# A change to a kernel

A Trainium2 kernel in Tile for eight cores. Each change is traced through the code before it is run; then its result is given, and at the end why.

## The inputs

From the reference program:

~~~python
D_MODEL = 1024
BATCH = 1
SEQ = 1024
DEPTH = 1
GRID_W = 64
CTX_LEN = 256
D_MIX = D_MODEL
D_SSM = D_MIX // 2
SSM_HEADDIM = 64
SSM_HEADS = D_SSM // SSM_HEADDIM
SSM_STATE = 128
SSM_GROUPS = 2
SSM_CONV = 5
SSD_CHUNK = 128
XBC_DIM = D_SSM + 2 * SSM_GROUPS * SSM_STATE
D_CONV = D_MIX - D_SSM
CONV_WIDTH = 31
IN_COLS = D_SSM + XBC_DIM + 2 * SSM_HEADS + 2 * D_CONV
PEER_HEADS = 8
PEER_KEY_DIM = 256
N_KEYS = 128
N_EXPERTS = N_KEYS * N_KEYS
PEER_TOPK = 16
PEER_BLOCK = 128
EPS = 1e-6
kernel_name = "hymba_ssd_conformer_peer_dit_layer"
_first_inputs = setup_float32
~~~

The reference program's inputs, by name, type and shape, before any split over the cores:

~~~text
x: bfloat16 [1, 1024, 1024]
c: bfloat16 [1, 1024]
ctx: bfloat16 [1, 256, 1024]
c_ctx: bfloat16 [1024]
ada_w: bfloat16 [1, 1024, 6144]
ada_b: bfloat16 [1, 6144]
norm1_w: bfloat16 [1, 1024]
norm2_w: bfloat16 [1, 1024]
w_in: bfloat16 [1, 1024, 2576]
ssm_conv_w: bfloat16 [1, 5, 1024]
ssm_conv_b: bfloat16 [1, 1024]
ssm_dt_bias: bfloat16 [1, 2, 8]
ssm_a_log: bfloat16 [1, 2, 8]
ssm_d: bfloat16 [1, 8]
ssm_norm_w: bfloat16 [1, 512]
cfm_conv_w: bfloat16 [1, 31, 512]
cfm_conv_b: bfloat16 [1, 512]
cfm_ln_w: bfloat16 [1, 512]
cfm_ln_b: bfloat16 [1, 512]
w_out: bfloat16 [1, 1024, 1024]
peer_wq: bfloat16 [1, 1024, 2048]
peer_subkeys: bfloat16 [1, 8, 2, 128, 128]
peer_u: bfloat16 [1, 16384, 1024]
peer_v: bfloat16 [1, 16384, 1024]
final_norm_w: bfloat16 [1024]
~~~

## The kernel

This version passes the check below. Parts that the changes do not touch are left out, as marked.

~~~python
import numpy as np
import ml_dtypes
import concourse.bass as bass
import concourse.tile as tile
from concourse import mybir
BF = mybir.dt.bfloat16
F32 = mybir.dt.float32
I32 = mybir.dt.int32
AF = mybir.ActivationFunctionType
OP = mybir.AluOpType
AX = mybir.AxisListType
RG = [list(range(8))]
CAND = [16 // (a + 1) for a in range(8)]
NC = 50
def input_shard_spec():
    ax = ("core_a", "core_b", "hbm")
    return {
        "peer_u": (None, ax, None),
        "peer_v": (None, ax, None),
    }
def _tables():
    i = np.arange(128)
# ... lines 23 to 45 left out
def kernel(tc, ins, outs):
    nc = tc.nc
    V, S, G, PE, SP = nc.vector, nc.scalar, nc.gpsimd, nc.tensor, nc.sync
    UNQ = nc.scalar
# ... lines 50 to 57 left out
    with es:
        C = es.enter_context(tc.sbuf_pool(name="const", bufs=1))
        PS = es.enter_context(tc.psum_pool(name="ps", bufs=1))
        P = es.enter_context(tc.sbuf_pool(name="persist", bufs=1))
        def bank(shape, dtype=F32, name="bank", tag="b"):
            return PS.tile(shape, dtype, name=name, tag=tag, bufs=4 if tag == "b" else 2)
        def mm(o, l, r, start, stop):
            PE.matmul(o, l, r, start=start, stop=stop)
        segs, cur = {}, [None, 0]
        def seg(name):
            ins_ = nc.cur_bb.bb.instructions
            if cur[0] is not None:
                segs.setdefault(cur[0], []).extend(ins_[cur[1]:])
            cur[0], cur[1] = name, len(ins_)
        def order(eng, *names, ready=False):
            et = eng.engine
            skip = () if ready else tc._collective_ready_signals
            ls = [[i for i in segs[n] if i.engine == et and i.name not in skip] for n in names]
            ls = [x for x in ls if x]
            for a, b in zip(ls, ls[1:]):
                for i in b:
                    for k in a:
                        tc.add_manual_dep(i, k.name, mybir.DependencyInfo(mybir.DependencyClass.NoSync, mybir.DependencyReason.DATA),
                                          reason="order")
        uid = [0]
        def rsqrt(s0, s1, r, eps):
            uid[0] += 1
            u = uid[0]
            v, y, t = (W.tile([128, 1], F32, name=f"r{c}{u}", tag=f"r{c}1") for c in "vyt")
            V.tensor_scalar(v[r], s0, s1, eps, OP.add, OP.add)
            V.tensor_scalar(y[r].bitcast(I32), v[r].bitcast(I32), -0.5, float(0x5F3759DF), OP.mult, OP.add)
            for _ in range(2):
                V.tensor_tensor(t[r], y[r], y[r], OP.mult)
                V.scalar_tensor_tensor(t[r], t[r], -0.5, v[r], OP.mult, OP.mult)
                V.scalar_tensor_tensor(y[r], t[r], 1.5, y[r], OP.add, OP.mult)
            return y
        cb = C.tile([128, 4, 128], BF, name="cb")
        ci = C.tile([128, 180], I32, name="ci")
        cc = C.tile([128, 16], F32, name="cc")
        ident, iota_b, mskF, mskB = cb[:, 0, :], cb[:, 1, :], cb[:, 2, :], cb[:, 3, :]
        xt = P.tile([128, 1024], BF, name="xt")
        skT = P.tile([128, 16, 128], BF, name="skT")
        xo = P.tile([128, 1024], F32, name="xo")
        g2b = P.tile([128, 1024], BF, name="g2b")
        fwb = P.tile([128, 1024], BF, name="fwb")
        h2T = P.tile([128, 8, 128], BF, name="h2T")
        uvb = P.tile([128, 16384], BF, name="uvb")
        big = P.tile([128, 24576], BF, name="big")
        t16 = P.tile([128, 8192], BF, name="t16")
# ... lines 107 to 109 left out
        w_z, w_c, hcT = k3(big[:, 16512:20608]), k3(big[:, 20608:22144]), k3(big[:, 22144:24192])
        wq = k3(big[:, 0:16384])
        adaU, adaR = k3(uvb[:, 0:2048]), k3(uvb[:, 2048:6144])
        ctx = [uvb[:, 6144 + q * 1024:7168 + q * 1024] for q in range(2)]
# ... lines 114 to 117 left out
        M = mx.enter_context(tc.sbuf_pool(name="mixer", bufs=1))
        W = mx.enter_context(tc.sbuf_pool(name="work", bufs=2))
        xw = M.tile([128, 2, 512], BF, name="xw")
        xd = M.tile([128, 2, 512], BF, name="xd")
        ST = M.tile([128, 2, 8, 128], BF, name="ST")
        sc0 = M.tile([128, 128], BF, name="sc0")
        sN = M.tile([128, 128], BF, name="sN")
        sA = M.tile([128, 128], BF, name="sA")
        sB = M.tile([128, 128], BF, name="sB")
        sC = M.tile([17, 256], BF, name="sC")
        sH = M.tile([31, 256], BF, name="sH")
        sD = M.tile([16, 128], BF, name="sD")
        V.memset(sD[:], 0.0)
        act0 = M.tile([1, 2], F32, name="act0")
        V.memset(act0[:], 0.0)
        S.activation(act0[:, 1:2], act0[:, 0:1], AF.Tanh)
        xh = W.tile([4, 1024], BF, name="xh", tag="xn", bufs=2)
        rowb = xo[:].bitcast(BF)[0:1, 0:1728]
        srow = M.tile([1, 40], BF, name="srow")
        w_out = M.tile([128, 8, 1024], BF, name="w_out")
# ... lines 138 to 165 left out
        smT = C.tile([128, 50], F32, name="smT")
        ctT = C.tile([128, 18], F32, name="ctT")
        hp = tc.high_priority(offset=9000)
        hp.__enter__()
        pt = bank([128, 1024], BF)
        PE.transpose(pt[:, 0:18], sc0[0:18, :], cb[0:18, 0, 0:18])
        V.tensor_copy(ctT[:], pt[:, 0:18])
        th = W.tile([128, 16], F32, name="th_c")
        sc2 = C.tile([128, 2, 8], BF, name="sc2")
        S.activation(th[:], ctT[:, 0:16], AF.Tanh, scale=0.5)
        V.scalar_tensor_tensor(sc2[:].rearrange("p a b -> p (a b)"), th[:], 1.0, ctT[:, 0:16], OP.add, OP.mult)
        pa = bank([128, 512], name="pada")
# ... lines 178 to 180 left out
        modm = C.tile([128, 2, 2], F32, name="modm")
        moda = C.tile([128, 8, 4], F32, name="moda")
# ... lines 183 to 195 left out
        pt = bank([128, 1024], BF)
        PE.transpose(pt[:, 0:12], sN[0:12, :], cb[0:12, 0, 0:12])
        n1T = C.tile([128, 12], F32, name="n1T")
        V.tensor_copy(n1T[:], pt[:, 0:12])
        def prs(o, ss, eps, V=V):
            p, n = o.shape
            v = W.tile([128, 2], F32, name="pv_", bufs=3)
            V.tensor_scalar(v[0:p, 0:n], ss, eps, None, OP.add)
            quake(o, v[0:p, 0:n], V)
        mh = C.tile([128, 2], F32, name="mh")
        G.memset(mh[:], -0.5)
        def grs(o, ss, eps):
            p, n = o.shape
            v = W.tile([128, 2], F32, name="pv_", bufs=3)
            G.tensor_scalar(v[0:p, 0:n], ss, eps, None, OP.add)
            G.tensor_tensor(o, v[0:p, 0:n], mh[0:p, 0:n], OP.pow)
        def quake(o, v, V=V):
            p, n = o.shape
            t = W.tile([128, 2], F32, name="pt_", bufs=3)[0:p, 0:n]
# ... lines 215 to 224 left out
        ssx = C.tile([128, 8], F32, name="ssx")
        rsx = C.tile([128, 8], F32, name="rsx")
        xn = W.tile([128, 1024], BF, name="xn", tag="xn", bufs=2)
        junk = W.tile([128, 1024], BF, name="junk", bufs=1)
# ... lines 229 to 231 left out
        seg(None)
        seg("xn")
        V.tensor_scalar(xn[:], xt[:], rsx[:, 0:1], 32.0, OP.mult, OP.mult)
        seg("px")
        pxs = [bank([128, 4, 128], BF, name="px") for _ in range(2)]
        for k in range(8):
            PE.transpose(pxs[k // 4][:, k % 4, :], xn[:, k * 128:(k + 1) * 128], ident)
        seg("sqh")
        junk = W.tile([128, 1024], BF, name="junk", bufs=1)
        S.activation(junk[0:4], xh[:], AF.Square, accum_out=ssx[0:4, 1:2])
# ... lines 242 to 246 left out
        xnh = W.tile([4, 1024], BF, name="xnh", tag="xn", bufs=2)
        seg("xnhv")
        V.tensor_scalar(xnh[:], xh[:], rsx[0:4, 1:2], 32.0, OP.mult, OP.mult)
        seg(None)
        ph = bank([128, 8, 4], BF, name="ph")
        for k in range(8):
            PE.transpose(ph[:, k, :], xnh[:, k * 128:(k + 1) * 128], cb[0:4, 0, 0:4])
        for q in range(2):
            junk = W.tile([128, 1024], BF, name="junk", bufs=1)
# ... lines 256 to 259 left out
        cvT = C.tile([128, 112], F32, name="cvT")
        pt = bank([128, 1024], BF, tag="v")
        PE.transpose(pt[:, 0:40], sB[0:40, :], cb[0:40, 0, 0:40])
        V.tensor_scalar(cvT[:, 0:40], pt[:, 0:40], 0.5, None, OP.mult)
        for j in range(8):
            seg("dgx%d" % j)
            for k in range(5):
                w1 = cvT[:, k * 8 + j:k * 8 + j + 1]
                if k % 3 == 1:
                    S.activation(dgx[:, j, k], ident, AF.Copy, scale=w1)
                else:
                    V.tensor_scalar(dgx[:, j, k], ident, w1, None, OP.mult)
        seg("bk")
        pt = bank([128, 1024], BF, tag="u")
        for j in range(2):
            PE.transpose(pt[:, j * 32:j * 32 + 31], sH[:, j * 128:(j + 1) * 128], cb[0:31, 0, 0:31])
        V.tensor_scalar(cvT[:, 40:102].rearrange("p (j k) -> p j k", j=2), pt[:, 0:64].rearrange("p (j k) -> p j k", j=2)[:, :, 0:31], 0.5, None, OP.mult)
        pt = bank([128, 1024], BF, tag="u")
        PE.transpose(pt[:, 0:10], sD[0:10, :], cb[0:10, 0, 0:10])
        V.tensor_scalar(cvT[:, 102:112], pt[:, 0:10], 0.5, None, OP.mult)
        dgc = M.tile([128, 2, 5, 128], BF, name="dgc")
        vvT = C.tile([128, 34], F32, name="vvT")
        pt = bank([128, 1024], BF, tag="u")
        for j in range(2):
            PE.transpose(pt[:, j * 32:j * 32 + 17], sC[:, j * 128:(j + 1) * 128], cb[0:17, 0, 0:17])
        V.tensor_scalar(vvT[:].rearrange("p (j k) -> p j k", j=2), pt[:, 0:64].rearrange("p (j k) -> p j k", j=2)[:, :, 0:17], 0.5, None, OP.mult)
        seg(None)
        hlf2 = C.tile([1, 128], BF, name="hlf2")
        one1 = C.tile([35, 128], BF, name="one1")
        hlf1 = C.tile([1, 128], BF, name="hlf1")
        V.memset(hlf1[:], 0.5)
        V.memset(one1[:], 1.0)
        cf = C.tile([128, 5, 128], F32, name="cf")
        triF, triB, sGT, sLT, ones32 = (cf[:, q, :] for q in range(5))
        neg = C.tile([128, 2, 128], BF, name="neg")
# ... lines 295 to 301 left out
        zp = M.tile([128, 2, 18, 64], BF, name="uva")
        V.memset(zp[:, :, 0], 0.0)
        V.memset(zp[:, :, 17], 0.0)
        uph = M.tile([128, 2, 2, 94], BF, name="uph")
        V.memset(uph[:], 0.0)
        xcT = M.tile([128, 2, 260], BF, name="xcT")
        V.memset(xcT[:, :, 0:2], 0.0)
        V.memset(xcT[:, :, 258:260], 0.0)
        pr = bank([128, 512], name="prow")
        mm(pr[:, 0:40], one1[0:1], srow[:], True, True)
        abc = C.tile([128, 16], F32, name="abc")
        dbc = C.tile([128, 8], F32, name="dbc")
        S.activation(abc[:], pr[:, 16:32], AF.Exp)
        V.tensor_scalar(abc[:], abc[:], -1.0, None, OP.mult)
        V.tensor_copy(dbc[:], pr[:, 32:40])
        ws1 = C.tile([128, 2, 8], F32, name="ws1")
        hp = tc.high_priority(offset=6000)
        hp.__enter__()
        for c in range(2):
            V.scalar_tensor_tensor(ws1[:, c], mod[:, 8:16, c], 1.0, n1T[:, 0:8], OP.add, OP.mult)
        hp.__exit__(None, None, None)
        gm, gm2 = moda[0:1, 0, 0:1], moda[0:1, 0, 0:2]
        G.tensor_copy(w_c[0:1, 0, 0:192:128], gm2)
        G.tensor_copy(adaR[0:1, 0, 0:1], gm)
        G.tensor_copy(w_g[0:1, 0:8:4, 0], gm2)
        SP.dma_start(w_c[:, :, 0:128], wv[:, :, bass.ds(grp * 128 + 1024, 128)])
        SP.dma_start(w_c[:, :, 128:192], wv[:, :, bass.ds(pid * 64 + 512, 64)])
        uns = [W.tile([128, 1024], BF, name="un", bufs=3) for _ in range(3)]
        for un in uns:
            G.tensor_copy(un[0:1, 0:1], gm)
        SP.dma_start(sA[0:8], rows(ins["norm2_w"][0]))
        SP.dma_start(sA[8:12], rows(ins["cfm_ln_w"][0]))
        SP.dma_start(sA[12:16], rows(ins["cfm_ln_b"][0]))
        SP.dma_start(sA[16:20], rows(ins["ssm_norm_w"][0]))
        SP.dma_start(rowb[:, 1024:1536], ins["cfm_conv_b"][:])
        for q in range(2):
            SP.dma_start(w_g[:, q * 4:q * 4 + 4], wv[:, q * 4:q * 4 + 4, 1552:2576])
        SP.dma_start(adaR, aw[:, :, bass.ds(pid * 512 + 2048, 512)])
        SP.dma_start(w_z, wv[:, :, 0:512])
        for e in range(3):
            SP.dma_start(uns[e][:], ins["peer_u"][0, e * 128:(e + 1) * 128, :])
        SP.dma_start(ci[:], d_i[:])
        def diags(dst, src, lo, hi, n):
            for o in range(lo, hi, n):
                m = min(n, hi - o)
                G.tensor_tensor(dst[:, o:o + m], ident.unsqueeze(1).to_broadcast([128, m, 128]),
                                src[:, o:o + m].unsqueeze(2).to_broadcast([128, m, 128]), OP.mult)
        dgc2 = dgc[:].rearrange("p a b c -> p (a b) c")
        G.tensor_copy(dgc2[0:1, 0:10, 0], moda[0:1].rearrange("p r i -> p (r i)")[:, 0:10])
        G.tensor_copy(dgh[0:1, 0:40:8, 0], moda[0:1].rearrange("p r i -> p (r i)")[:, 0:5])
        diags(dgc2, cvT[:, 102:112], 0, 10, 10)
        seg("dgh0")
        diags(dgh, cvT[:, 40:102], 0, 16, 8)
        seg("dgh1")
        diags(dgh, cvT[:, 40:102], 16, 40, 8)
# ... lines 357 to 360 left out
        hT = M.tile([128, 8, 132], BF, name="hT")
        seg('hT')
        for k in range(8):
            if k < 4:
                V.tensor_scalar(hT[:, k, 2:130], pxs[0][:, k], ws1[:, 0, k:k + 1], mod[:, k, 0:1], OP.mult, OP.add)
            else:
                S.activation(hT[:, k, 2:130], pxs[1][:, k - 4], AF.Identity, bias=mod[:, k, 0:1], scale=ws1[:, 0, k:k + 1])
        hh = W.tile([128, 8, 4], F32, name="hh", bufs=1)
        V.tensor_tensor(hh[:], ph[:], ws1[:, 0].unsqueeze(2).to_broadcast([128, 8, 4]), OP.mult)
        V.tensor_tensor(hh[:], hh[:], mod[:, 0:8, 0:1].to_broadcast([128, 8, 4]), OP.add)
        V.tensor_scalar(hT[:, :, 0:2], hh[:, :, 0:2], cc[:, 0:1], None, OP.mult)
        V.tensor_scalar(hT[:, :, 130:132], hh[:, :, 2:4], cc[:, 1:2], None, OP.mult)
        seg(None)
        hp.__exit__(None, None, None)
# ... lines 375 to 377 left out
        for q in range(2):
            seg("xc")
            if q == 0:
                V.scalar_tensor_tensor(rsx[:, 4:6], ws1[:, 0, 0:2], 0.0, rsx[:, 2:4], OP.mult, OP.add)
            xc = W.tile([128, 1024], BF, name="xc", tag="xn", bufs=2)
            V.tensor_scalar(xc[:], ctx[q], rsx[:, 4 + q:5 + q], 32.0, OP.mult, OP.mult)
            seg("pc")
            pc = bank([128, 8, 128], BF, name="pc", tag="u")
            for k in range(8):
                PE.transpose(pc[:, k, :], xc[:, k * 128:(k + 1) * 128], ident)
            seg(None)
            pcx.append(pc)
# ... lines 390 to 393 left out
        g1b = M.tile([128, 1024], BF, name="g1b")
        modf = C.tile([128, 16], BF, name="modf")
# ... lines 396 to 398 left out
        def softplus(o, ps, n):
            ab_ = W.tile([128, 32], F32, name="spa")
            u = W.tile([128, 32], F32, name="spu")
            y = W.tile([128, 32], F32, name="spy")
            e = W.tile([128, 32], F32, name="spe")
            f = W.tile([128, 32], F32, name="spf")
            ab_, u, y, e, f = (t[:, 0:n] for t in (ab_, u, y, e, f))
            S.activation(ab_, ps, AF.Abs)
            S.activation(u, ab_, AF.Exp, scale=-1.0)
            V.tensor_scalar(y, u, 0.1146439, -0.40841664, OP.mult, OP.add)
            V.tensor_tensor(y, y, u, OP.mult)
# ... lines 410 to 419 left out
        for k in range(8):
            mm(pd[:, 0:16], hT[:, k, 2:130], w_x[:, k, 1024:1040], False, k == 7)
        xbT = M.tile([128, 8, 132], BF, name="xbT")
        for j0 in (0, 3, 6):
# ... lines 424 to 426 left out
            for kh, j in [(kh, j) for kh in range(2) for j in range(n)]:
                for k in range(kh * 4, kh * 4 + 4):
                    c0 = (j0 + j) * 128
                    mm(pb[:, j * 132:(j + 1) * 132], w_x[:, k, c0:c0 + 128], hT[:, k, :],
                       k == 0 and j == 0, k == 7 and j == n - 1)
            seg(None)
            o = xbT[:, j0:j0 + n, :].rearrange("p a b -> p (a b)")
            (S.copy if j0 == 3 else V.tensor_copy)(o, pb[:, 0:n * 132])
            if j0 == 0:
                dt = C.tile([128, 16], F32, name="dt")
                ac = C.tile([128, 16], F32, name="ac")
                softplus(dt[:], pd[:, 0:16], 16)
                V.tensor_tensor(ac[:], dt[:], abc[:], OP.mult)
                pk = bank([128, 512], name="pcum", tag="v")
                mm(pk[:, 0:8], triF, ac[:, 0:8], True, True)
                mm(pk[:, 8:16], triB, ac[:, 8:16], True, True)
                mm(pk[:, 16:32], ones32, ac[:], True, True)
                acum = C.tile([128, 32], F32, name="acum")
                nac = C.tile([128, 16], F32, name="nac")
                V.tensor_copy(acum[:], pk[:, 0:32])
                V.tensor_scalar(nac[:], acum[:, 0:16], -1.0, None, OP.mult)
                stm = M.tile([128, 8, 132], BF, name="stm")
                ets = C.tile([128, 16], F32, name="ets")
                eac = C.tile([128, 16], F32, name="eac")
                wst = C.tile([128, 16], F32, name="wst")
                t3 = W.tile([128, 16], F32, name="t3", bufs=1)
# ... lines 453 to 457 left out
        def silu2(o, ps, n, tag="th512"):
            t = W.tile([128, 384 if tag == "thc" else 512], F32, name="ths", tag=tag, bufs=1 if tag == "thc" else 2)
            S.activation(t[:, 0:n], ps, AF.Tanh)
            V.scalar_tensor_tensor(o, t[:, 0:n], 1.0, ps, OP.add, OP.mult)
        def conv_t(src, j0, nj, t0, o):
            p = bank([128, 512], name="pcv")
            mm(p[:, 0:nj * 128], hlf1[:], rowb[:, j0 * 128:(j0 + nj) * 128], True, False)
            for j in range(nj):
                for k in range(5):
                    mm(p[:, j * 128:(j + 1) * 128], src[:, j0 + j, t0 + k:t0 + k + 128], dgx[:, j0 + j, k], False, j == nj - 1 and k == 4)
            silu2(o, p[:, 0:nj * 128], nj * 128)
        xs = M.tile([128, 512], BF, name="xs")
        Bn = M.tile([128, 256], BF, name="Bn")
        BCT = M.tile([128, 4, 128], BF, name="BCT")
        conv_t(xbT, 4, 2, 0, Bn[:])
        conv_t(xbT, 0, 4, 0, xs[:])
        def hb(ap):
            return ap.unsqueeze(2).to_broadcast([128, 8, 64])
# ... lines 476 to 484 left out
        wo = ins["w_out"][0].rearrange("(k p) c -> p k c", p=128)
        seg("wol")
        V.tensor_copy(w_out[0:1, 0:8:4, 0], stm[0:1, 0, 0:2])
        SP.dma_start(w_out[:, 0:4], wo[:, 0:4])
        SP.dma_start(w_out[:, 4:8], wo[:, 4:8])
        seg(None)
        sk = M.tile([128, 16, 128], BF, name="sk")
        rcv = M.tile([128, 8, 132], BF, name="rcv")
        with tc.collective(replica_groups=RG, shared_outs=[rcv[:]], sems=1, stream="c3") as c3:
            n3 = c3.remote_dma_broadcast_einops(rcv[:], stm[:], remote_sem=c3.sems[0], rearrange="R p S f -> S p R f")
            c3.wait_inc(c3.sems[0], n3, acquire=[rcv[:]])
        rw = xo[:].bitcast(BF)[32:35, 0:2048].rearrange("p (h f) -> p h f", h=8)
        pcr = bank([128, 512], name="pcr", tag="v")
        mm(pcr[0:8, 0:128], ac[:, 0:8], triF, True, True)
        mm(pcr[0:8, 128:256], ac[:, 8:16], triB, True, True)
        cr = fwb[:].bitcast(F32)[0:8, 0:256]
        cqs = [sC[0:8], sH[0:8], fwb[0:8, 512:768]]
        S.copy(cr, pcr[0:8, 0:256])
        for i in range(3):
            cq = cqs[i]
            G.tensor_copy(cq, cr)
            if i < 2:
                G.tensor_tensor(cr, cr, cq, OP.subtract)
            seg("rw")
            SP.dma_start(rw[i:i + 1], cq)
            seg(None)
        pt = bank([128, 1024], BF, tag="u")
        PE.transpose(pt[:, 0:20], sA[0:20, :], cb[0:20, 0, 0:20])
        V.tensor_copy(smT[:, 0:8], pt[:, 0:8])
        lnh = C.tile([128, 12], F32, name="lnh")
        V.tensor_scalar(lnh[:], pt[:, 8:20], 0.5, None, OP.mult)
        catT = M.tile([128, 8, 128], BF, name="catT")
        hp = tc.high_priority(offset=3000)
        hp.__enter__()
        for q in range(2):
            for k in range(8):
# ... lines 521 to 523 left out
                else:
                    S.activation(o, pcx[q][:, k], AF.Identity, bias=mod[:, k, 1:2], scale=ws1[:, 1, k:k + 1])
        pd = bank([128, 512], name="pdc", tag="v")
        for q in range(2):
# ... lines 528 to 531 left out
        dtc = C.tile([128, 2, 16], F32, name="dtc")
        acc = C.tile([128, 2, 16], F32, name="acc")
        softplus(dtc[:].rearrange("p a b -> p (a b)"), pd[:, 0:32], 32)
        V.tensor_tensor(acc[:], dtc[:], abc[:].unsqueeze(1).to_broadcast([128, 2, 16]), OP.mult)
        pk = bank([128, 512], name="pcumc", tag="v")
        mm(pk[:, 0:8], sGT, acc[:, 0, 0:8], True, False)
# ... lines 538 to 542 left out
        wsc = C.tile([128, 4, 8], F32, name="wsc")
        wc = C.tile([128, 4], F32, name="wc")
# ... lines 545 to 552 left out
        hp.__enter__()
        seg('ctx2')
        pxc = bank([128, 2, 256], name="pxc")
        for j, m in ((0, 128), (1, 64)):
# ... lines 557 to 567 left out
        xbc = M.tile([128, 2, 192], BF, name="xbc")
# ... lines 569 to 571 left out
        xwc = M.tile([128, 2, 2, 64], BF, name="xwc")
# ... lines 573 to 575 left out
        snd = M.tile([128, 8, 2, 64], BF, name="snd")
# ... lines 577 to 590 left out
        modn = C.tile([128, 4, 2], F32, name="modn")
        modb = C.tile([128, 8, 8], F32, name="modb")
# ... lines 593 to 601 left out
        pgb = bank([128, 512], name="pgb", tag="u")
        seg("glu")
        for pg, base in ((pgb, 512), (pga, 0)):
            for j in (2, 3, 0, 1):
                for k in range(8):
                    mm(pg[:, j * 128:(j + 1) * 128], w_g[:, k, base + j * 128:base + (j + 1) * 128], hT[:, k, 2:130], k == 0, k == 7)
        seg(None)
        thg = W.tile([128, 512], F32, name="thg", tag="thg", bufs=1)
        um = M.tile([128, 2, 128], BF, name="um")
        seg('um')
        S.activation(thg[:], pgb[:], AF.Tanh, scale=0.5)
        V.scalar_tensor_tensor(um[:].rearrange("p a t -> p (a t)"), thg[:, 256:512], 1.0, pga[:, 256:512], OP.add, OP.mult)
        seg(None)
        seg("c2")
        with tc.collective(replica_groups=RG, shared_outs=[zp[:]], sems=1, stream="c2") as c2:
            n2 = c2.remote_dma_broadcast_einops(zp[:, :, 1:17, :].rearrange("p k r c -> p k (r c)"), um[:],
                                                remote_sem=c2.sems[0], repeat="R p k t -> S p k (R t)")
            c2.wait_inc(c2.sems[0], n2, acquire=[zp[:]])
        seg(None)
        hp.__exit__(None, None, None)
        for j in range(2):
            V.scalar_tensor_tensor(uph[:, j, :, 15:79], thg[:, j * 128:(j + 1) * 128].rearrange("p (r c) -> p r c", c=64), 1.0,
                                   pga[:, j * 128:(j + 1) * 128].rearrange("p (r c) -> p r c", c=64), OP.add, OP.mult)
        seg("modf")
        modr = modb[:].rearrange("p r (i c) -> p (r i) c", c=2)
        V.tensor_copy(modf[:, 0:8], modr[:, 0:8, 0])
        V.tensor_copy(modf[:, 8:16], modr[:, 24:32, 0])
        seg(None)
        seg("g1b")
        for w, dst in ((0, g1b),):
            for q in range(2):
                p = bank([128, 512], name="pgb2", tag="u")
                for k in range(4):
                    mm(p[:, k * 128:(k + 1) * 128], modf[:, w + q * 4 + k:w + q * 4 + k + 1].to_broadcast([128, 128]), ident, True, True)
                S.copy(dst[:, q * 512:(q + 1) * 512], p[:])
        seg(None)
        G.tensor_copy(dgh[0:1, 40:62, 0], stm[0:1, 0, 0:22])
        diags(dgh, cvT[:, 40:102], 40, 62, 4)
        G.tensor_copy(dgv[0:1, 16:34, 0], dgh[0:1, 44:62, 0])
        diags(dgv, vvT[:], 16, 34, 4)
        hp = tc.high_priority(offset=3000)
        hp.__enter__()
        seg('rec')
        et = rcv[:, :, 128:132].bitcast(F32)
        for n in range(7):
            c = n
            V.scalar_tensor_tensor(snd[:, c + 1, 0], snd[:, c, 0], et[:, c, 0:1], rcv[:, c, 0:64], OP.mult, OP.add)
            c = 7 - n
            V.scalar_tensor_tensor(snd[:, c - 1, 1], snd[:, c, 1], et[:, c, 1:2], rcv[:, c, 64:128], OP.mult, OP.add)
        seg(None)
        hp.__exit__(None, None, None)
        sin = M.tile([128, 8, 2, 64], BF, name="sin")
# ... lines 654 to 664 left out
        UT = [k3(u) for u in UTs]
        id2 = M.tile([128, 128], BF, name="id2")
        def put(e, un, eng, ident=ident):
            p = bank([128, 8, 128], BF, name="put", tag="u")
            for k in range(8):
                PE.transpose(p[:, k], un[:, k * 128:(k + 1) * 128], ident)
            (S.copy if eng == 0 else V.tensor_copy)(UT[e], p[:])
        def un_load(q, un, e):
            q.dma_start(un, ins["peer_u"][0, e * 128:(e + 1) * 128, :])
        seg("xd")
        for d in range(2):
            V.tensor_tensor(v3(xd[:, d]), v3(xs[:]), hb(dt[:, d * 8:d * 8 + 8]), OP.mult)
        y0 = fwb[:].bitcast(F32)
        V.tensor_tensor(v3(y0), v3(xs[:]), hb(dbc[:]), OP.mult)
        seg(None)
        for k in range(8):
            for q in range(2):
                i = k * 2 + q
                seg(("fold0" if i < 2 else "fold") if i < 4 else "vf%d" % ((i >= 7) + (i >= 12)))
                (G if i < 4 else V).tensor_tensor(w_out[:, k, q * 512:(q + 1) * 512], w_out[:, k, q * 512:(q + 1) * 512], g1b[:, q * 512:(q + 1) * 512], OP.mult)
        seg(None)
        hp = tc.high_priority(offset=2000)
        hp.__enter__()
        seg('prb')
        for d in range(2):
            for q in range(2):
                p = bank([128, 4, 128], name="prb")
                mm(p[:], one1[32:35], rw[:, q * 4:q * 4 + 4, d * 128:(d + 1) * 128], True, False)
                mm(p[:], ident, neg[:, d].unsqueeze(1).to_broadcast([128, 4, 128]), False, True)
                for h in range(4):
                    c = d * 8 + q * 4 + h
                    S.activation(ST[:, d, q * 4 + h], p[:, h], AF.Exp, bias=nac[:, c:c + 1])
        V.memset(hlf2[:], 0.5)
        seg(None)
        seg('pz')
        pz = bank([128, 512], name="pz")
        for k in range(8):
            mm(pz[:], hT[:, k, 2:130], w_z[:, k], k == 0, k == 7)
        thz = W.tile([128, 512], F32, name="thz", tag="th512")
        zs = M.tile([128, 512], BF, name="zs")
        S.activation(thz[:], pz[:], AF.Tanh, scale=0.5)
        V.scalar_tensor_tensor(zs[:], thz[:], 1.0, pz[:], OP.add, OP.mult)
        seg(None)
        seg('pbct')
        p = bank([128, 512], name="pbct")
        for j in range(4):
            o = p[:, j * 128:(j + 1) * 128]
            mm(o, rowb[:, (4 + j) * 128:(5 + j) * 128], hlf2[:], True, False)
            for k in range(5):
                mm(o, dgx[:, 4 + j, k], xbT[:, 4 + j, k:k + 128], False, k == 4)
        silu2(BCT[:].rearrange("p a b -> p (a b)"), p[:], 512)
        seg(None)
        seg('pbc')
        pbc = bank([128, 512], name="pbc")
        for g in range(2):
            mm(pbc[:, g * 128:(g + 1) * 128], BCT[:, g], BCT[:, 2 + g], True, True)
        BC = M.tile([128, 2, 128], BF, name="BC")
        S.copy(BC[:].rearrange("p g l -> p (g l)"), pbc[:, 0:256])
        for d in range(2):
            for q in range(2):
                V.tensor_tensor(ST[:, d, q * 4:q * 4 + 4], ST[:, d, q * 4:q * 4 + 4], BC[:, q].unsqueeze(1).to_broadcast([128, 4, 128]), OP.mult)
        seg(None)
        seg('pyd')
        ez = M.tile([128, 2, 512], BF, name="ez")
        for d in range(2):
            V.tensor_tensor(v3(ez[:, d]), v3(zs[:]), hb(eac[:, d * 8:d * 8 + 8]), OP.mult)
        pyd = bank([128, 512], name="pyd")
        for h in range(8):
            for d in range(2):
                mm(pyd[:, h * 64:(h + 1) * 64], ST[:, d, h], xd[:, d, h * 64:(h + 1) * 64], d == 0, d == 1)
        V.tensor_tensor(y0, y0, pyd[:], OP.add)
        V.tensor_tensor(y0, y0, zs[:], OP.mult)
        seg(None)
        hp.__exit__(None, None, None)
        lu = [big[:, 16384 + i * 1024:17408 + i * 1024] for i in range(8)]
        seg("lds")
        lv = big[:, 16384:24576].rearrange("p (e d) -> p e d", e=8)
        uv = ins["peer_u"][0].rearrange("(e p) d -> p e d", p=128)
        seg("lv")
        SP.dma_start(lv[:, 0:3], uv[:, 3:6])
        SP.dma_start(lv[:, 3:8], uv[:, 11:16])
        seg("sk")
        SP.dma_start(sk[:], ins["peer_subkeys"][0].rearrange("h q k d -> k (h q) d"))
        seg("wq")
        for k in range(0, 8, 4):
            SP.dma_start(wq[:, k:k + 4], ins["peer_wq"][0].rearrange("(k p) c -> p k c", p=128)[:, k:k + 4])
        seg(None)
        with tc.high_priority(offset=4000):
            seg('poff')
            for d in range(2):
                po = bank([128, 512], name="poff")
                for g in range(2):
                    mm(po[:, g * 256:(g + 1) * 256], BCT[:, 2 + g], sin[:, g * 4:g * 4 + 4, d], g == 0, g == 1)
                yt = W.tile([128, 512], F32, name="yt", tag="th512")
                V.tensor_tensor(yt[:], po[:], ez[:, d], OP.mult)
                V.tensor_tensor(y0, y0, yt[:], OP.add)
            seg(None)
            seg('gn')
            gy = y0
            ssg = C.tile([128, 2], F32, name="ssg")
            rg = C.tile([128, 2], F32, name="rg")
            for g in range(2):
                junk = W.tile([128, 1024], BF, name="junk", bufs=1)
                S.activation(junk[:, 0:256], gy[:, g * 256:(g + 1) * 256], AF.Square, accum_out=ssg[:, g:g + 1])
            grs(rg[:], ssg[:], 1024e-6)
            gn = h2T[:].rearrange("p k t -> p (k t)")[:, 512:1024]
            for g in range(2):
                V.tensor_scalar(gn[:, g * 256:(g + 1) * 256], gy[:, g * 256:(g + 1) * 256], rg[:, g:g + 1], 32.0, OP.mult, OP.mult)
            seg(None)
            seg('pgt')
            pgt = bank([128, 4, 128], BF, name="pgt")
            for j in range(4):
                PE.transpose(pgt[:, j], gn[:, j * 128:(j + 1) * 128], ident)
            V.tensor_tensor(catT[:, 0:4], pgt[:], lnh[:, 8:12].unsqueeze(2).to_broadcast([128, 4, 128]), OP.mult)
            seg(None)
        pcf = bank([128, 512], name="pcf", tag="v")
        pch = bank([128, 2, 2, 64], name="pch", tag="v")
        for j in range(2):
# ... lines 783 to 785 left out
        seg(None)
        seg('pcf')
        mm(pcf[:], one1[0:1], rowb[:, 1024:1536], True, False)
        cvh = M.tile([128, 256], BF, name="cvh")
        V.tensor_copy(cvh[:], pch[:].rearrange("p a b c -> p (a b c)"))
        for j in range(2):
            mm(pcf[:, j * 128:(j + 1) * 128], cvh[:, j * 128:(j + 1) * 128], ident, False, False)
        for j in range(2):
            for k in range(17):
                mm(pcf[:, 256 + j * 128:384 + j * 128], zp[:, j, k:k + 2, :], dgv[:, j * 17 + k], False, j == 1 and k == 16)
        seg(None)
        seg('ln')
        st = W.tile([128, 6], F32, name="bnst")
        mv = W.tile([128, 2], F32, name="mv")
        rl = W.tile([128, 1], F32, name="rl")
        seg("bn")
        V.bn_stats(st[:], pcf[:])
        V.bn_aggr(mv[:], st[:])
        seg("ln")
        grs(rl[:], mv[:, 1:2], 1e-6)
        ln = h2T[:].rearrange("p k t -> p (k t)")[:, 0:512]
        V.tensor_scalar(ln, pcf[:], mv[:, 0:1], rl[:, 0:1], OP.subtract, OP.mult)
        seg(None)
        seg('plt')
        plt = bank([128, 4, 128], BF, name="plt", tag="v")
        for j in range(4):
            PE.transpose(plt[:, j], ln[:, j * 128:(j + 1) * 128], ident)
        seg(None)
        seg('lt')
        lt = W.tile([128, 4, 128], F32, name="lt", tag="th512")
        ltt = W.tile([128, 4, 128], F32, name="ltt", tag="th512")
        for j in range(4):
            S.activation(lt[:, j], plt[:, j], AF.Identity, bias=lnh[:, 4 + j:5 + j], scale=lnh[:, j:j + 1])
        S.activation(ltt[:], lt[:], AF.Tanh)
        V.scalar_tensor_tensor(catT[:, 4:8].rearrange("p a b -> p (a b)"), ltt[:].rearrange("p a b -> p (a b)"), 1.0,
                               lt[:].rearrange("p a b -> p (a b)"), OP.add, OP.mult)
        seg(None)
        ws2 = C.tile([128, 8], F32, name="ws2")
        V.scalar_tensor_tensor(ws2[:], modr[:, 16:24, 0], 1.0, smT[:, 0:8], OP.add, OP.mult)
        V.tensor_scalar(ws2[:], ws2[:], 32.0, None, OP.mult)
        with tc.high_priority(offset=-2000):
            for e in range(3):
                seg("pt%d" % e)
                put(e, uns[e], int(e == 1))
            seg(None)
        with tc.high_priority(offset=-1000):
# ... lines 832 to 834 left out
            seg(None)
        seg("ring")
        ring = [W.tile([128, 1024], BF, name="un", bufs=3) for _ in range(3)]
        for i in range(3):
            un_load(SP, ring[i][:], 6 + i)
        for i in range(2):
            un_load(SP, lu[i], 9 + i)
# ... lines 842 to 852 left out
        with tc.high_priority(offset=4000):
            ss2 = C.tile([128, 4], F32, name="ss2")
            seg('popc')
            for q in range(2):
                p = pops[q]
# ... lines 858 to 860 left out
                junk = W.tile([128, 1024], BF, name="junk", bufs=1)
                S.activation(junk[:, 0:512], p[:], AF.Square, accum_out=ss2[:, q:q + 1])
            seg(None)
            seg("n2a")
            V.tensor_scalar(ss2[:, 2:3], ss2[:, 0:1], ss2[:, 1:2], 1024e-6, OP.add, OP.add)
            seg("n2")
            G.tensor_tensor(ss2[:, 3:4], ss2[:, 2:3], mh[:, 0:1], OP.pow)
            xn2 = W.tile([128, 1024], BF, name="xn2", tag="xn", bufs=2)
            V.tensor_scalar(xn2[:, 0:512], pops[0][:], ss2[:, 3:4], None, OP.mult)
            S.activation(xn2[:, 512:1024], pops[1][:], AF.Copy, scale=ss2[:, 3:4])
            ph2 = [bank([128, 4, 128], BF, name="ph2", tag="v") for _ in range(2)]
            for k in range(8):
                PE.transpose(ph2[k // 4][:, k % 4, :], xn2[:, k * 128:(k + 1) * 128], ident)
            for k in range(8):
                if k < 4:
                    V.tensor_scalar(h2T[:, k], ph2[0][:, k], ws2[:, k:k + 1], modr[:, 8 + k, 0:1], OP.mult, OP.add)
                else:
                    S.activation(h2T[:, k], ph2[1][:, k - 4], AF.Identity, bias=modr[:, 8 + k, 0:1], scale=ws2[:, k:k + 1])
            for q in range(2):
                V.tensor_copy(xo[:, q * 512:(q + 1) * 512], pops[q][:])
# ... lines 881 to 890 left out
        with tc.high_priority(offset=0):
            for q in range(2):
                seg("psk%d" % q)
                p = bank([128, 8, 128], BF, name="psk", tag="u")
                for k in range(8):
                    PE.transpose(p[:, k], sk[:, q * 8 + k], ident)
                S.copy(skT[:, q * 8:(q + 1) * 8], p[:])
                seg(None)
        with tc.high_priority(offset=0):
            for i in range(3):
                seg("pt%d" % (6 + i))
                put(6 + i, ring[i], i % 2, id2[:])
                seg(None)
        for i, e in enumerate((9, 10)):
# ... lines 905 to 908 left out
        R = es.enter_context(tc.sbuf_pool(name="peer", bufs=1, reuse_waits="tile"))
        W = es.enter_context(tc.sbuf_pool(name="work2", bufs=2, reuse_waits="tile"))
        qT = R.tile([128, 16, 128], BF, name="qT", tag="qi")
        for m in range(4):
            p = bank([128, 4, 128], name="pq")
            for i in range(4):
                seg("q%d" % (m * 4 + i))
                for k in range(8):
                    c0 = (m * 4 + i) * 128
                    mm(p[:, i], wq[:, k, c0:c0 + 128], h2T[:, k], k == 0, k == 7)
            seg(None)
            (V.tensor_copy if m % 2 == 0 else S.copy)(qT[:, m * 4:m * 4 + 4], p[:])
        order(V, "dgx0", "xn", "dgx1", "xnhv", "dgx2", "hT", "dgx3", "xc")
        order(V, "xnhv", "bk", "hT")
        order(V, "dgx3", "dgx4", "dgx5", "dgx6", "dgx7")
        order(S, "sqh", "dgx1", "dgx2", "hT", "dgx3")
        order(PE, "px", "bk")
        order(PE, "pxb0", "pxb3", "pxb6", "pc")
        order(V, "dgv", "rec")
        order(V, "xd", "um", "modf", "rec", "vf0", "pz", "vf1", "pbct", "vf2", "pbc", "pyd", "poff", "bn", "pt1", "ln", "gn", "pgt", "lt", "pt5", "pt11", "pt12", "n2a", "pt14", "n2")
        order(PE, "ctx2", "phc")
        order(PE, "glu", "g1b", "prb")
        order(PE, "ctx2", "prb", "pz", "pbct", "pch0", "pbc", "pch1", "pyd", "poff", "pcf", "pt0", "pt1", "pt2", "pt3", "pt4", "plt", "pgt", "pops0", "pt5", "pops1", "pt11", "popc", "pt12", "pt13", "pt14", "pt15", "psk0", "n2")
        order(S, "ctx2", "um", "prb")
        order(S, "wsc", "prb")
        order(S, "pt0", "gn", "pt2", "pt3", "pt4", "lt", "popc", "pt13", "n2")
        order(SP, "rw", "wol", "lv", "sk", "wq", "ring")
        order(G, "fold0", "c2", "c4", "fold")
        order(G, "c4", "c5", ready=True)
        fill = ["psk1"] + ["pt%d" % e for e in (6, 7, 8, 9, 10)]
        seq = ["n2"]
        for i in range(16):
            seq += ["q%d" % i] + (fill[i - 1:i] if i else [])
        order(PE, *seq)
        order(S, "n2", "psk0", "psk1")
        order(V, "n2", "pt15")
        sv = R.tile([128, 16, 16], F32, name="sv")
        for m in range(4):
            p = bank([128, 4, 128], name="psc")
            for i in range(4):
                mm(p[:, i], qT[:, m * 4 + i], skT[:, m * 4 + i], True, True)
            pk_ = W.tile([128, 4, 128], I32, name="spk", bufs=1)
            V.scalar_tensor_tensor(pk_[:], p[:].bitcast(I32), -128, ci[:, 0:128].unsqueeze(1).to_broadcast([128, 4, 128]),
                                   OP.bitwise_and, OP.bitwise_or)
            for i in range(4):
                x = pk_[:, i].bitcast(F32)
                a = m * 4 + i
                tm = W.tile([128, 128], F32, name="tm", bufs=4)
# ... lines 957 to 959 left out
        ii = R.tile([128, 256], I32, name="ii")
        i12 = R.tile([128, 8, 2, 16], BF, name="i12")
        V.tensor_scalar(ii[:], sv[:].rearrange("p a b -> p (a b)").bitcast(I32), 127, None, OP.bitwise_and)
        V.tensor_copy(i12[:].rearrange("p a b c -> p (a b c)"), ii[:])
        cand = R.tile([128, 8, NC], F32, name="cand")
# ... lines 965 to 971 left out
        cp = R.tile([128, 8, NC], I32, name="cp")
        V.scalar_tensor_tensor(cp[:], cand[:].bitcast(I32), -256, ci[:, 128:128 + NC].unsqueeze(1).to_broadcast([128, 8, NC]),
                               OP.bitwise_and, OP.bitwise_or)
        best = R.tile([128, 8, 16], F32, name="best")
        for h in range(8):
            x = cp[:, h].bitcast(F32)
            tm = W.tile([128, NC], F32, name="tm2", bufs=4)
# ... lines 979 to 981 left out
        gt = R.tile([128, 8, 16], F32, name="gt")
        gs = R.tile([128, 8], F32, name="gs")
# ... lines 984 to 987 left out
        trp = R.tile([128, 3, 128], BF, name="trp")
        V.tensor_tensor(trp[:, 2].rearrange("p (h k) -> p h k", h=8), gt[:], gs[:].unsqueeze(2).to_broadcast([128, 8, 16]), OP.mult)
        ab = R.tile([128, 2, 128], I32, name="ab")
        abf = R.tile([128, 2, 128], BF, name="abf")
# ... lines 992 to 998 left out
        iot = R.tile([128, 128, 16], BF, name="iot", tag="qi")
# ... lines 1000 to 1011 left out
        for q in range(3):
            PE.transpose(ptr[:, q], trp[:, q], ident)
        trT = R.tile([128, 3, 128], BF, name="trT")
        V.tensor_copy(trT[:], ptr[:])
        Gr = []
        for j in range(4):
# ... lines 1018 to 1031 left out
            gr = R.tile([128, 8, 512], BF, name=f"gr{j}")
# ... lines 1033 to 1037 left out
        A = R.tile([128, 16, 8, 128], BF, name="A")
        UO = (0, 1, 2, 3, 4, 5, 11, 12, 13, 14, 15, 6, 7, 8, 9, 10)
# ... lines 1040 to 1045 left out
        G.tensor_tensor(g2b[:].rearrange("p (k c) -> p k c", c=128), ident.unsqueeze(1).to_broadcast([128, 8, 128]),
                        modf[:, 8:16].unsqueeze(2).to_broadcast([128, 8, 128]), OP.mult)
        Vt = []
        for e in UO:
# ... lines 1050 to 1054 left out
        seg(None)
        order(G, "n2", "c5", "fwbs")
        fin = late[:, 8192:16384].rearrange("p (r d) -> p r d", r=8)
        yo = xo
        yf = late[:, 0:2048].bitcast(F32)
        so = R.tile([128, 1024], BF, name="so")
        ssf = R.tile([128, 4], F32, name="ssf")
        ov = out[0].rearrange("(r j t) d -> j t r d", j=4, t=32)
        PIECES = [[(0, 4), (4, 8)]] * 3 + [[(0, 4), (4, 6), (6, 8)]]
        def tsum(j, i):
            d0, d1 = PIECES[j][i]
            x = RJ[j][:, :, d0 * 32:d1 * 32]
            seg(f"ts{j}{i}")
            for n in (4, 2, 1):
                V.tensor_tensor(x[:, 0:n], x[:, 0:n], x[:, n:2 * n], OP.add)
            seg(None)
        def tmul(j, i):
# ... lines 1072 to 1075 left out
            for d in range(d0, d1):
                PE.matmul(p[r, (d - d0) * 128:(d - d0 + 1) * 128], RJ[j][:, 0, d * 32:(d + 1) * 32], g2b[:, d * 128:(d + 1) * 128],
                          start=True, stop=True, tile_position=(0, 32 * j))
            seg(f"tm{j}{i}")
# ... lines 1080 to 1087 left out
        def tend(j):
# ... lines 1089 to 1095 left out
            else:
                V.tensor_scalar(so[r, 0:576], yf[r, 0:576], ssf[r, k:k + 1], None, OP.mult)
                S.activation(so[r, 576:1024], yf[r, 576:1024], AF.Copy, scale=ssf[r, k:k + 1])
            seg(f"ag{j}")
            with tc.collective(replica_groups=RG, shared_outs=[fin[r]], sems=1, stream="ag") as cj:
# ... lines 1101 to 1104 left out
        def a2a(j, h, lo, hi):
            sj = e4[j % 2].rearrange("p (r f) -> p r f", r=8)[:, :, lo:hi]
            rj = e4[2 + j % 2].rearrange("p (r f) -> p r f", r=8)[:, :, lo:hi]
            seg(f"a2a{j}{h}")
            with tc.collective(replica_groups=RG, shared_outs=[rj], sems=1, stream=f"a2a{h}") as cj:
                nj = cj.remote_dma_broadcast_einops(rj, sj, remote_sem=cj.sems[0], rearrange="R p S f -> S p R f")
                cj.wait_inc(cj.sems[0], nj, acquire=[rj])
            seg(None)
        RJ = [e4[2 + j % 2].rearrange("p (r f) -> p r f", r=8) for j in range(4)]
# ... lines 1114 to 1159 left out
~~~

## The check

Each version is built for the chip and then run in the instruction-level simulator with its race detector on. The run must end, and the outputs must be finite and agree with the reference within bounds. A version can fail by a data race, a semaphore race, a deadlock, NaN or inf, wrong values, a read of memory that it has not written, or a refusal by the build. The simulator fills memory that was never written with NaN and refuses most reads of bytes that still belong to an earlier tile. Tile gives a tile its slot at its first write; tiles of one tag take their slots in the order in which the code first writes them, while other ready work may be reordered; a deadlock over slots is found when the kernel is built.

## Change 1, to the kernel above

~~~diff
--- before.py
+++ after.py
@@ -312,8 +312,10 @@
         abc = C.tile([128, 16], F32, name="abc")
         dbc = C.tile([128, 8], F32, name="dbc")
         S.activation(abc[:], pr[:, 16:32], AF.Exp)
+        seg("abc")
         V.tensor_scalar(abc[:], abc[:], -1.0, None, OP.mult)
         V.tensor_copy(dbc[:], pr[:, 32:40])
+        seg(None)
         ws1 = C.tile([128, 2, 8], F32, name="ws1")
         hp = tc.high_priority(offset=6000)
         hp.__enter__()
@@ -338,9 +340,11 @@
             SP.dma_start(w_g[:, q * 4:q * 4 + 4], wv[:, q * 4:q * 4 + 4, 1552:2576])
         SP.dma_start(adaR, aw[:, :, bass.ds(pid * 512 + 2048, 512)])
         SP.dma_start(w_z, wv[:, :, 0:512])
+        seg("uns")
         for e in range(3):
             SP.dma_start(uns[e][:], ins["peer_u"][0, e * 128:(e + 1) * 128, :])
         SP.dma_start(ci[:], d_i[:])
+        seg(None)
         def diags(dst, src, lo, hi, n):
             for o in range(lo, hi, n):
                 m = min(n, hi - o)
@@ -502,6 +506,7 @@
         S.copy(cr, pcr[0:8, 0:256])
         for i in range(3):
             cq = cqs[i]
+            seg("rwp")
             G.tensor_copy(cq, cr)
             if i < 2:
                 G.tensor_tensor(cr, cr, cq, OP.subtract)
@@ -636,7 +641,10 @@
                 S.copy(dst[:, q * 512:(q + 1) * 512], p[:])
         seg(None)
         G.tensor_copy(dgh[0:1, 40:62, 0], stm[0:1, 0, 0:22])
+        seg("dgh2")
         diags(dgh, cvT[:, 40:102], 40, 62, 4)
+        seg(None)
+        order(G, "rwp", "dgh2")
         G.tensor_copy(dgv[0:1, 16:34, 0], dgh[0:1, 44:62, 0])
         diags(dgv, vvT[:], 16, 34, 4)
         hp = tc.high_priority(offset=3000)
@@ -918,21 +926,21 @@
                     mm(p[:, i], wq[:, k, c0:c0 + 128], h2T[:, k], k == 0, k == 7)
             seg(None)
             (V.tensor_copy if m % 2 == 0 else S.copy)(qT[:, m * 4:m * 4 + 4], p[:])
-        order(V, "dgx0", "xn", "dgx1", "xnhv", "dgx2", "hT", "dgx3", "xc")
-        order(V, "xnhv", "bk", "hT")
+        order(V, "dgx0", "xn", "dgx1", "xnhv", "hT", "abc", "dgx2", "dgx3", "xc")
+        order(V, "hT", "bk")
         order(V, "dgx3", "dgx4", "dgx5", "dgx6", "dgx7")
-        order(S, "sqh", "dgx1", "dgx2", "hT", "dgx3")
+        order(S, "sqh", "dgx1", "hT", "dgx2")
         order(PE, "px", "bk")
         order(PE, "pxb0", "pxb3", "pxb6", "pc")
         order(V, "dgv", "rec")
-        order(V, "xd", "um", "modf", "rec", "vf0", "pz", "vf1", "pbct", "vf2", "pbc", "pyd", "poff", "bn", "pt1", "ln", "gn", "pgt", "lt", "pt5", "pt11", "pt12", "n2a", "pt14", "n2")
+        order(V, "xd", "modf", "um", "rec", "vf0", "pz", "vf1", "pbct", "vf2", "pbc", "pyd", "poff", "bn", "pt1", "ln", "gn", "pgt", "lt", "pt5", "pt11", "pt12", "n2a", "pt14", "n2")
         order(PE, "ctx2", "phc")
-        order(PE, "glu", "g1b", "prb")
-        order(PE, "ctx2", "prb", "pz", "pbct", "pch0", "pbc", "pch1", "pyd", "poff", "pcf", "pt0", "pt1", "pt2", "pt3", "pt4", "plt", "pgt", "pops0", "pt5", "pops1", "pt11", "popc", "pt12", "pt13", "pt14", "pt15", "psk0", "n2")
+        order(PE, "glu", "pz", "g1b", "prb")
+        order(PE, "ctx2", "prb", "pbct", "pch0", "pbc", "pch1", "pyd", "poff", "pcf", "pt0", "pt1", "pt2", "pt3", "pt4", "plt", "pgt", "pops0", "pt5", "pops1", "pt11", "popc", "pt12", "pt13", "pt14", "pt15", "psk0", "n2")
         order(S, "ctx2", "um", "prb")
         order(S, "wsc", "prb")
         order(S, "pt0", "gn", "pt2", "pt3", "pt4", "lt", "popc", "pt13", "n2")
-        order(SP, "rw", "wol", "lv", "sk", "wq", "ring")
+        order(SP, "wol", "rw", "uns", "lv", "sk", "wq", "ring")
         order(G, "fold0", "c2", "c4", "fold")
         order(G, "c4", "c5", ready=True)
         fill = ["psk1"] + ["pt%d" % e for e in (6, 7, 8, 9, 10)]
~~~

### Trace

**Step 1. The hunks in order.**
- Hunk 1: `seg("abc")` around the two V instructions that scale `abc` and copy `dbc` out of `pr` (`prow`, tag "b").
- Hunk 2: `seg("uns")` around four SP loads: the three `uns` tiles (W tag "un") and `ci`.
- Hunk 3: `seg("rwp")` around the G copy and subtract on `cq` and `cr`.
- Hunk 4: `seg("dgh2")` around the third `diags(dgh, ...)`, then `order(G, "rwp", "dgh2")`.
- Hunk 5: V chains: `hT` and `abc` move ahead of `dgx2`, and `bk` goes after `hT`. S chain: `hT` comes before `dgx2`. V chain: `modf` comes before `um`. PE chains: `pz` comes after `glu` and before `g1b` and `prb`, and leaves the chain after `prb`. SP: `wol`, `rw`, `uns`, `lv`, and so on.
- No tile, shape, semaphore or operand is added; only scheduling edges change.

**Step 2. Do the new names exist when `order` reads them?** `seg(name)` files the previous segment's instructions when the next `seg` is called. "abc", "uns" and "dgh2" are each closed by `seg(None)`. "rwp" is closed three times by `seg("rw")`, and `setdefault(...).extend` gathers all three trips: G copy and subtract for i = 0 and 1, copy only for i = 2. `order(G, "rwp", "dgh2")` stands after both are closed. No missing key arises.

**Step 3. Can `hT` before `dgx2` and `bk` form a cycle?** `hT` reads `pxs`, `ph`, `ws1`, `mod` and `cc`. `pxs` comes from `xn` and `ph` from `xnh`; both V segments still precede `hT`. `dgx2` writes `dgx[:, 2]`, and `bk` writes `cvT[:, 40:112]` and `vvT`; none of these is an input of `hT`. On S the chain is `sqh`, `dgx1`, `hT`, `dgx2`; `dgx1` reads `cvT[:, 0:40]`, evacuated outside `bk`. `mod` is built in lines partly left out, but they are traced before `bk`. No edge returns from `dgx2` or `bk` to `hT` in the printed code.

**Step 4. Does `abc` after `hT` strand a bank?** `pr` holds a "b" bank until `V.tensor_copy(dbc[:], pr[:, 32:40])`, now after `hT`. Before it in tag "b" stand the two `px` banks and `ph`, all freed by reads in `hT`. `hT` needs no "b" bank taken after `prow`. The readers of `abc` and `dbc` are `ac`, `acc` and `y0`, and `ac` sits behind `hT` anyway through `pd`. This closes.

**Step 5. `bk` and tag "u" (two slots).** `bk` takes three "u" banks: 1, 2, then 3 once bank 1 is evacuated by V, after `hT`. The next "u" banks are the two `pc`, whose `xc` is already ordered after `hT` and `dgx3`. `hT` takes no "u" bank, so the postponement costs only time.

**Step 6. SP and G.** `wol` needs `stm` and is traced before `rw`. `rw` needs `cq`, from `S.copy(cr, ...)` and G. The `uns` loads now follow `rw`; their consumers, the `put` calls and the late use of `ci`, are not upstream of `rw`. The tiles' first writes are `G.tensor_copy(un[0:1, 0:1], gm)`, which do not move. On G, `rwp` depends on `pcr`, which depends on `ac`; `dgh2` is not upstream of that. No cycle here.

**Step 7. `modf` before `um`: could `modf` need `um`'s exchange?** `c2` sends `um`. `modf` reads `modb`, whose filling lines are left out. However, the unchanged `order(G, "fold0", "c2", "c4", "fold")` puts `fold0` before `c2`. `fold0` reads `g1b`, which is built from `modf`. In code that passes, `modf` therefore cannot wait on `c2` or on `c4` behind it. The edge `modf` to `um` closes no loop through those collectives.

**Step 8. `order(PE, "glu", "pz", "g1b", "prb")`: which banks are involved?** `g1b` takes `tag="u"`. The other two are:

`p = bank([128, 4, 128], name="prb")`
`pz = bank([128, 512], name="pz")`

`bank` has the default `tag="b"` and allocates with `tag=tag, bufs=4`. The `name` does not select the slots. So `prb` and `pz` share tag "b".

Trips of the `prb` loop: (d,q) = (0,0), (0,1), (1,0), (1,1). That is four tiles, each first written by `mm(p[:], one1[32:35], rw[...], True, False)`. Only afterwards does the code write `pz`, first at k = 0 with `mm(pz[:], hT[:, 0, 2:130], w_z[:, 0], True, False)`. The code order of first writes in tag "b" is therefore prb0, prb1, prb2, prb3, pz, pbct.

**Step 9. Is that order binding against the new edges?** Tiles of one tag are first written in the order in which the code writes them. So `pz` at k = 0 must come after prb3's first matmul, and prb3 after prb0 to prb2.

`order` loops `for i in b: for k in a`, making every PE instruction of the later segment depend on every one of the earlier. The pairs are (glu, pz), (pz, g1b) and (g1b, prb). So prb0's first matmul waits for all `g1b` matmuls, and these wait for all eight `pz` matmuls. But `pz` cannot take its slot until prb0 to prb3 have been first written. The cycle is pz → g1b → prb0 … prb3 → pz.

**Step 10. Can anything loosen it?** Four free slots in tag "b" do not help, because the block is the order of first writes rather than a lack of slots. The raised priority around these segments is the same for both, and priority does not remove an edge. The edges are NoSync, yet they still constrain the order on PE. Both segments hold PE instructions, so neither list is dropped as empty.

**Step 11. Did the old chains ever invert a tag?** Before, the chain ran `prb`, `pz`, `pbct`, `pbc`, `pyd`, `poff`, the code's own order in tag "b". `pch0` before `pcf` in tag "v" also follows the first writes, since `pcf` is first written by `mm(pcf[:], one1[0:1], ...)` after the `pch` loop. The new `pz` before `prb` is an inversion inside one tag.

**Step 12. Weighing.** The moved `hT`, `abc`, `bk`, `modf`, `uns` and `rwp` edges show no fault. The data inputs of `pz`, namely `hT` and `w_z`, are ready early, and no race or stale read is suggested. The remaining fault is the slot-order cycle of step 9. It does not depend on timing, since each edge stands on every schedule, and it would be met while the kernel is built, before any value is computed. The forecast is a deadlock over the "b" slots.

Verdict before the run: it deadlocks (chance of passing: 7 in 100).

### Result

The version deadlocked.

~~~text
concourse.bass_interp.DeadlockException: Deadlock detected!
Core 0, ins I-849, InstRegisterAlu from kernel.py::621 deadlocked waiting for instruction I-922, InstTensorTensor from kernel.py::692 to start in instruction I-849
Core 0, ins I-849, InstRegisterAlu from kernel.py::621 deadlocked waiting for instruction I-923, InstTensorTensor from kernel.py::692 to start in instruction I-849
Core 0, ins I-850, InstRemoteDMABroadcastHostgenTriggerAnt from kernel.py::622 deadlocked waiting for instruction I-849, InstRegisterAlu from kernel.py::621 to start in instruction I-850
Core 0, ins I-850, InstRemoteDMABroadcastHostgenTriggerAnt from kernel.py::622 deadlocked waiting for instruction I-923, InstTensorTensor from kernel.py::692 to start in instruction I-850
Core 0, ins I-850, InstRemoteDMABroadcastHostgenTriggerAnt from kernel.py::622 deadlocked waiting for instruction I-922, InstTensorTensor from kernel.py::692 to start in instruction I-850
Core 0, ins I-851, InstRemoteWaitInc from kernel.py::624 deadlocked waiting for instruction I-850, InstRemoteDMABroadcastHostgenTriggerAnt from kernel.py::622 to complete in instruction I-851
Core 0, ins I-851, InstRemoteWaitInc from kernel.py::624 deadlocked waiting for instruction I-923, InstTensorTensor from kernel.py::692 to start in instruction I-851
Core 0, ins I-851, InstRemoteWaitInc from kernel.py::624 deadlocked waiting for instruction I-922, InstTensorTensor from kernel.py::692 to start in instruction I-851
Core 0, ins I-857, InstMatmult from kernel.py::65 deadlocked waiting for instruction I-971, InstMatmult from kernel.py::65 to start in instruction I-857
Core 0, ins I-857, InstMatmult f
~~~

## Trying a fix

Step 9 found this cycle. I-849 (621) waits for `fold0`'s I-922 and I-923 (692), which need `g1b`; I-857, likely `g1b`, waits for I-971, likely `pz`. The message is cut. A repair must write `pz` before `prb` in tag "b", keeping the new PE edges.

~~~diff
--- before.py
+++ after.py
@@ -694,4 +694,13 @@
         hp = tc.high_priority(offset=2000)
         hp.__enter__()
+        seg('pz')
+        pz = bank([128, 512], name="pz")
+        for k in range(8):
+            mm(pz[:], hT[:, k, 2:130], w_z[:, k], k == 0, k == 7)
+        thz = W.tile([128, 512], F32, name="thz", tag="th512")
+        zs = M.tile([128, 512], BF, name="zs")
+        S.activation(thz[:], pz[:], AF.Tanh, scale=0.5)
+        V.scalar_tensor_tensor(zs[:], thz[:], 1.0, pz[:], OP.add, OP.mult)
+        seg(None)
         seg('prb')
         for d in range(2):
@@ -704,13 +713,4 @@
                     S.activation(ST[:, d, q * 4 + h], p[:, h], AF.Exp, bias=nac[:, c:c + 1])
         V.memset(hlf2[:], 0.5)
-        seg(None)
-        seg('pz')
-        pz = bank([128, 512], name="pz")
-        for k in range(8):
-            mm(pz[:], hT[:, k, 2:130], w_z[:, k], k == 0, k == 7)
-        thz = W.tile([128, 512], F32, name="thz", tag="th512")
-        zs = M.tile([128, 512], BF, name="zs")
-        S.activation(thz[:], pz[:], AF.Tanh, scale=0.5)
-        V.scalar_tensor_tensor(zs[:], thz[:], 1.0, pz[:], OP.add, OP.mult)
         seg(None)
         seg('pbct')
~~~

The first writes in tag "b" become `pz`, then the four `prb` tiles, which agrees with `glu`, `pz`, `g1b`, `prb`. The bank of `pz` stays held until its V reader after `vf0`, so `prb` has three other slots, each freed by its own `Exp` reads. The order in tag "th512" is unchanged. What remains is a second cycle through a "b" tile in left-out lines, or one that the first deadlock hid; passing is likelier than not. Chance of passing: 77 in 100.

The patched version passed the check.

The pass confirms that writing `pz` first in tag "b" removes the cycle with the new PE chains intact; the patched version was not run on a chip. The patch cures the fault for the check and gives up no part of the change. "A repair must write `pz` before `prb` in tag "b"" is too narrow: `bank` also offers tags "u" and "v", untried here. That I-857 and I-971 are `g1b` and `pz` remains a reading.

## Why change 1 failed

The deciding rule, stated in the check, is that tiles of one tag are first written in code order; a manual edge cannot reverse it, and free slots do not loosen it. Before the change these lines were protected because their PE chains put `g1b` before `prb` and `prb` before `pz`, which agrees with code order.

On a chip. The build stops while the instructions are being ordered, so no program exists and nothing reaches a chip.

The trace in hindsight. Steps 8 and 9 decided it, and both hold. The recounts hold too: four `prb` tiles, eight `pz` matmuls, three "u" banks in `bk` on two slots. Step 5's "next" banks, step 4's list of holders and step 11's "after the `pch` loop" rest partly on left-out lines. Step 7 cites the `fold0` before `c2` edge but does not foresee that `c2` would head the report as a victim downstream. The patched version leaves every `order` call of the change as it was, so its pass settles the doubts about `abc` and `bk` after `hT`, `modf` before `um`, and `rwp` and `uns` for the checker. No second fault showed.

To carry over. When a manual order puts one segment ahead of another, compare the tags of the tiles that the two write first, in SBUF as in PSUM. If they share a tag, the new order must not put a later tile's first write ahead of an earlier one's; otherwise the first writes must change places in the code, or one tile must take another tag whose own order allows it.
